# A change to a kernel

A Trainium2 kernel in Tile. Each change is traced through the code before it is run; then its result is given, and at the end why.

## The inputs

From the reference program:

~~~python
D_MODEL = 1024
BATCH = 1
SEQ = 2048
DEPTH = 2
GRID_W = 64
CHUNK = 128
Q_BLOCK = 128
D_A = D_MODEL // 2
H_A = 8
HD_A = D_A // H_A
D_B = D_MODEL // 2
HEAD_DIM = 64
H_B = D_B // HEAD_DIM
KV_HEADS = 2
Q_PER_KV = H_B // KV_HEADS
D_KV = KV_HEADS * HEAD_DIM
ROPE_AXIS_DIM = HEAD_DIM // 2
ROPE_THETA = 10000.0
EPS = 1e-6
SPLITS = (D_A, D_A, D_A, D_B, D_KV, D_KV, D_B)
D_IN = sum(SPLITS)
D_MIX = D_A + D_B
kernel_name = "hybrid_gmlp_axial_gqa_encoder"
_drawn_inputs = setup_inputs
def setup_inputs(seed: int = 0) -> dict:
    key = jax.random.key(seed)
    ks = jax.random.split(key, 12)
    f32 = jnp.float32
    x = jax.random.normal(ks[0], (BATCH, SEQ, D_MODEL), f32)
    w_in = jax.random.normal(ks[1], (DEPTH, D_MODEL, D_IN), f32) * D_MODEL ** -0.5
    w_out = jax.random.normal(ks[2], (DEPTH, D_MIX, D_MODEL), f32) * D_MIX ** -0.5
    pre_g = 1.0 + 0.05 * jax.random.normal(ks[3], (DEPTH, D_MODEL), f32)
    post_g = 1.0 + 0.05 * jax.random.normal(ks[4], (DEPTH, D_MODEL), f32)
    ln_a_g = 1.0 + 0.05 * jax.random.normal(ks[5], (DEPTH, D_A), f32)
    ln_a_b = 0.02 * jax.random.normal(ks[6], (DEPTH, D_A), f32)
    spatial_w = jax.random.normal(ks[7], (DEPTH, H_A, CHUNK, CHUNK), f32) * CHUNK ** -0.5
    spatial_b = 1.0 + 0.05 * jax.random.normal(ks[8], (DEPTH, H_A, CHUNK), f32)
    q_norm_g = 1.0 + 0.05 * jax.random.normal(ks[9], (DEPTH, HEAD_DIM), f32)
    k_norm_g = 1.0 + 0.05 * jax.random.normal(ks[10], (DEPTH, HEAD_DIM), f32)
    return {"x": x, "w_in": w_in, "w_out": w_out, "pre_g": pre_g, "post_g": post_g,
            "ln_a_g": ln_a_g, "ln_a_b": ln_a_b, "spatial_w": spatial_w, "spatial_b": spatial_b,
            "q_norm_g": q_norm_g, "k_norm_g": k_norm_g}
def setup_inputs(seed=0):
    import zlib
    import numpy as np
    out = dict(_drawn_inputs(seed))
    spreads = {}
    factors = {'ln_a_b': 3.579, 'q_norm_g': 8.0, 'k_norm_g': 8.0}
    for name, (base, spread) in spreads.items():
        noise = np.random.default_rng([zlib.crc32(name.encode()), seed]).standard_normal(out[name].shape)
        drawn = base * np.exp(spread * noise) if base else spread * noise
        out[name] = __import__('jax').numpy.asarray(drawn.astype(out[name].dtype))
    for name, factor in factors.items():
        out[name] = (out[name] * factor).astype(out[name].dtype)
    return out
~~~

## The kernel

This version passes the check below. Parts that the changes do not touch are left out, as marked.

~~~python
from contextlib import ExitStack
import concourse.bass as bass
import concourse.tile as tile
from concourse import bass_utils, mybir
from concourse.bass import ds, ts
from concourse.masks import make_identity
from concourse._compat import with_exitstack
F32 = mybir.dt.float32
F32R = mybir.dt.float32r
F16 = mybir.dt.float16
I32 = mybir.dt.int32
AF = mybir.ActivationFunctionType
# ... lines 13 to 15 left out
DRAM = bass.MemoryType.DRAM
P = 128
D = 1024
ND = D // P
GRP = 512
TPG = GRP // P
NH = 8
HD = 64
NKV = 2
EPS = 1e-6
WB = 256
C_U, C_VA, C_GA, C_Q, C_K, C_GB = 0, 512, 1024, 1536, 2048, 2304
RSQRT_MAGIC = float(0x5F3759DF)
# ... lines 29 to 31 left out
NORM_SCALE = -8192.0 / D ** 0.5
@with_exitstack
def encoder(ctx: ExitStack, tc, x, w_in, w_out, pre_g, post_g, ln_a_g, ln_a_b,
            spatial_w, spatial_b, q_norm_g, k_norm_g, rope, out):
    nc = tc.nc
    S = x.shape[1]
# ... lines 38 to 43 stand in the diff
    wp = ctx.enter_context(tc.tile_pool(name="wp", bufs=5))
    fp = ctx.enter_context(tc.tile_pool(name="fp", bufs=12))
    rowp = ctx.enter_context(tc.tile_pool(name="rowp", bufs=5))
    lay = ctx.enter_context(tc.tile_pool(name="lay", bufs=1))
    small = ctx.enter_context(tc.tile_pool(name="small", bufs=2))
    psum = ctx.enter_context(tc.tile_pool(name="psum", bufs=1, space=PSUM))
    dram = ctx.enter_context(tc.tile_pool(name="dram", bufs=1, space=DRAM))
# ... lines 51 to 53 left out
        return wp.tile(shape, dt, name=name, tag="w")
    def f_t(name, n=GRP, dt=F32):
        return fp.tile([P, n], dt, name=name, tag="f")
    def row_t(name, shape=(P, D), dt=F32):
        return rowp.tile(list(shape), dt, name=name, tag="row")
    def ps_t(name):
        return psum.tile([P, GRP], F32, name=name, tag="ps", bufs=8)
# ... lines 61 to 65 left out
            def f(*args, **kw):
                return tc.keep_in_program_order(call(*args, **kw))
            return f
    PE, ACT, DVE, POOL = Pinned(nc.tensor), Pinned(nc.scalar), Pinned(nc.vector), Pinned(nc.gpsimd)
    ident = const.tile([P, P], F32, name="ident")
    make_identity(nc, ident)
    ones1 = const.tile([1, P], F32, name="ones1")
    nc.vector.memset(ones1, 1.0)
    two = const.tile([P, 32], F32, name="two")
    nc.vector.memset(two, 2.0)
    ws_d = dram.tile([P, 2, NH * P], F32, name="ws_d")
    xn_d = [[dram.tile([P, D], F32, name=f"xn_{l}_{t}") for t in range(NT)] for l in range(DEPTH - 1)]
    q_d = [dram.tile([NH, 2, HD, GRP], F32, name=f"q_d{g}") for g in range(NG)]
# ... lines 79 to 84 stand in the diff
        return x[0, t * P:(t + 1) * P, :] if l == 0 else xn_d[l - 1][t]
    def x_dst(l, t):
        return out[0, t * P:(t + 1) * P, :] if l == DEPTH - 1 else xn_d[l][t]
    def rsqrt_steps(ms, n, tag, v):
        y = small.tile([P, n], F32, name="rs_y", tag=f"rs_y{tag}")
        t = small.tile([P, n], F32, name="rs_t", tag=f"rs_t{tag}")
        steps = [lambda: v.tensor_scalar(y.bitcast(I32), ms.bitcast(I32), -0.5, RSQRT_MAGIC, ALU.mult, ALU.add)]
        for _ in range(3):
            steps += [lambda: v.tensor_tensor(t, y, y, ALU.mult),
                      lambda: v.scalar_tensor_tensor(t, t, -0.5, ms, ALU.mult, ALU.mult),
                      lambda: v.scalar_tensor_tensor(y, t, 1.5, y, ALU.add, ALU.mult)]
        return y, steps
    def rsqrt_row_steps(ss, z, tag, v):
        m = small.tile([P, 1], F32, name="rs_m", tag=f"rs_m{tag}")
        t = small.tile([P, 1], F32, name="rs_t", tag=f"rs_t{tag}")
        steps = [lambda: v.tensor_scalar(m, ss[:, 0:1], ss[:, 1:2], D * EPS, ALU.add, ALU.add),
                 lambda: v.tensor_scalar(z.bitcast(I32), m.bitcast(I32), -0.5, RSQRT_MAGIC, ALU.mult, ALU.add)]
        for c in (-3.0, -12.0, -768.0):
            steps += [lambda: v.scalar_tensor_tensor(t, z, z, m, ALU.mult, ALU.mult),
                      lambda c=c: v.scalar_tensor_tensor(z, t, c, z, ALU.add, ALU.mult)]
        return steps
    def rsqrt(ms, n, tag):
        y, steps = rsqrt_steps(ms, n, tag, nc.vector)
        for f in steps:
# ... lines 109 to 112 left out
    class Background:
        def __init__(self):
            self.now = 0
            self.jobs = []
        def add(self, delay, f):
            self.jobs.append((self.now + delay, f))
            self.jobs.sort(key=lambda j: j[0])
        def tick(self):
            self.now += 1
            for _ in range(2):
                if self.jobs and self.jobs[0][0] <= self.now:
                    self.jobs.pop(0)[1]()
        def flush(self):
            while self.jobs:
                self.jobs.pop(0)[1]()
    bg = Background()
    PASSES = ((0, 0), (0, 1), (1, 0))
# ... lines 130 to 135 stand in the diff
            nc.sync.dma_start(self.g_pre, pre_g[self.l].rearrange("(t p) -> p t", p=P))
            self.w_kv = self.split_w(raw)
        def gains(self):
            l = self.l
            self.two = lay.tile([P, 32], F32, name="two_v")
            self.gain_q = lay.tile([P, 2, HD], F32, name="gain_q")
            self.gain_k = lay.tile([P, 2, HD], F32, name="gain_k")
            for gain, src in ((self.gain_k, k_norm_g), (self.gain_q, q_norm_g)):
                nc.sync.dma_start(gain[:, 0, :], src[l].partition_broadcast(P))
                gv = gain[:, 1, :].rearrange("p (a h i) -> p a h i", a=2, h=2)
                sv = src[l].rearrange("(a h i) -> a h i", a=2, h=2)
                for h in range(2):
                    nc.sync.dma_start(gv[:, :, h, :], sv[:, 1 - h, :].partition_broadcast(P))
            nc.vector.tensor_scalar_mul(self.gain_q, self.gain_q, HD ** -0.5)
        def spatial_weights(self):
            l = self.l
            self.lng = lay.tile([P, 4], F32, name="lng")
            nc.sync.dma_start(self.lng, ln_a_g[l].rearrange("(t p) -> p t", p=P))
            self.zbias = lay.tile([P, 4, P], F32, name="zbias")
            wsT = row_t("wsT")
            for hf in range(2):
                raw = f_t("fa")
                nc.sync.dma_start(raw.rearrange("p (g j) -> p g j", g=4),
                                  spatial_w[l, 4 * hf:4 * hf + 4].rearrange("g i j -> i g j"))
                hi = f_t("fh", dt=F32R)
                lo = f_t("fl", dt=F32R)
                def t(hf=hf, raw=raw, hi=hi, lo=lo):
                    ps = ps_t("pt")
                    for g in range(4):
                        PE.transpose(ps[:, g * P:(g + 1) * P], raw[:, g * P:(g + 1) * P], ident)
                    sl = slice(hf * GRP, (hf + 1) * GRP)
                    nc.vector.tensor_copy(wsT[:, sl], ps)
                    nc.scalar.copy(hi, wsT[:, sl])
# ... lines 169 to 175 stand in the diff
            nc.sync.dma_start(sb, spatial_b[l:l + 1].rearrange("o g i -> o (g i)"))
            for c in range(4):
                def b(c=c):
                    ps = ps_t("pt")
                    PE.matmul(ps[:, 0:2 * P], lnb[:, c * P:(c + 1) * P], wsT[:, 2 * c * P:(2 * c + 2) * P],
                              start=True, stop=False)
# ... lines 182 to 188 stand in the diff
            for i, c in enumerate(cols):
                nc.sync.dma_start(raw[:, :, i * n:(i + 1) * n],
                                  w_in[self.l, :, c:c + n].rearrange("(d p) e -> p d e", p=P))
            return raw
        def split_w(self, raw):
            hi = w_t([P, ND, WB], "w_hi")
            lo = w_t([P, ND, WB], "w_lo")
            for d in range(ND):
                g = self.g_pre[:, d:d + 1]
                nc.scalar.activation(hi[:, d], raw[:, d], AF.Copy, scale=g)
                nc.vector.scalar_tensor_tensor(lo[:, d], raw[:, d], g, hi.bitcast(F32)[:, d],
                                               ALU.mult, ALU.subtract)
            return hi, lo
        def hT_jobs(self, g, tail=False):
            hT = [big_t([P, 2, ND // 2, GRP], "hT") for _ in range(2)]
            xs = [None] * TPG
# ... lines 205 to 222 stand in the diff
                        nc.scalar.activation(junk, xt[i], AF.Square, accum_out=parts[:, i:i + 1])
                    z = small.tile([P, 1], F32, name="rs_x", bufs=4)
                    for f in rsqrt_row_steps(parts, z, "x", nc.vector):
                        f()
                    for i in range(2):
                        nc.vector.tensor_scalar(xt[i], xt[i], z, 1.0 / NORM_SCALE, ALU.mult, ALU.mult)
                return f
            def trans(j, q):
                def f():
                    ps = ps_t("pt").rearrange("p (d t) -> p d t", d=4)
                    for d in range(4):
                        PE.transpose(ps[:, d, :], xs[j][q][:, d * P:(d + 1) * P], ident)
                    sl = slice(j * P, (j + 1) * P)
                    act.copy(hT[q][:, 0, :, sl], ps)
                    dve.tensor_tensor(hT[q][:, 1, :, sl], ps, hT[q].bitcast(F32)[:, 0, :, sl], ALU.subtract)
                return f
            return hT, [prep(j) for j in range(TPG)], [trans(j, q) for j in range(TPG) for q in range(2)]
        def proj_tok(self, hT, j, w, ps=None, c0=0):
            if ps is None:
                ps = ps_t("pp")
            n = 0
            for a, b in PASSES:
# ... lines 245 to 248 left out
                bg.tick()
            return ps
        def proj_ch(self, hT, w, c0):
            ps = ps_t("pp")
            n = 0
            for a, b in PASSES:
                for d in range(ND):
# ... lines 256 to 258 left out
                    if n % 4 == 0:
                        bg.tick()
            return ps
        def rope_rows(self, g, gain):
            cs = f_t("fa").rearrange("p (t a d) -> p t a d", t=TPG, a=2)
            nc.sync.dma_start(cs.rearrange("p t a d -> p t (a d)"),
                              rope[g * GRP:(g + 1) * GRP, :].rearrange("(t p) e -> p t e", p=P))
# ... lines 266 to 295 left out
        def do_kv(self, g, banks):
            k_st, k_lo, v_st, _ = self.kv
# ... lines 298 to 304 left out
            for i, kr in enumerate(krs):
                for j in range(2):
# ... lines 307 to 311 left out
                    def trans(t=t, kk=kk):
# ... lines 313 to 321 left out
        def do_q(self, g, banks, b):
            qrs = self.norm_rope([ps.rearrange("p (t h d) -> p t h d", t=2, d=HD) for ps in banks], 4,
                                 self.rope_rows(g, self.gain_q))
            for i, qr in enumerate(qrs):
                def trans(i=i, qr=qr):
# ... lines 327 to 340 left out
        def do_va(self, g, vs, ws):
# ... lines 342 to 349 left out
            for j, vh in enumerate(vs):
                nc.vector.tensor_scalar(vh, vh, mv[:, j, 0:1], rs[:, j:j + 1], ALU.subtract, ALU.mult)
                s = Obj()
                def split(s=s, vh=vh):
# ... lines 354 to 396 left out
        def scale_v(self):
            v_st, v_16 = self.kv[2:]
            v32 = v_st.bitcast(F32).rearrange("p t k d -> p (t k) d")[:, :, 0:HD]
            top = small.tile([P, 2], F32, name="v_top")
            row = small.tile([1, 1], F32, name="v_row")
            e = small.tile([P, 1], F32, name="v_exp")
# ... lines 403 to 405 left out
            def spread():
                ps = ps_t("pt")
                PE.transpose(ps[0:1, 0:P], top[:, 0:1], ident)
                nc.vector.tensor_reduce(row, ps[0:1, 0:P], AX.X, ALU.max)
                self.top = ps_t("pt")
                PE.matmul(self.top[:, 0:1], ones1, row, start=True, stop=True)
            def scale():
                nc.vector.tensor_copy(e, self.top[:, 0:1])
                ei = e.bitcast(I32)
                nc.vector.tensor_scalar(ei, ei, EXP_BITS, None, ALU.bitwise_and)
                nc.vector.tensor_scalar(ei, ei, float(64 << 23), None, ALU.max)
                nc.vector.tensor_scalar(ei, ei, -1.0, V_TOP, ALU.mult, ALU.add)
                nc.vector.tensor_scalar(self.two, two, e, None, ALU.mult)
            def apply(i):
                def f():
                    t = slice(4 * i, 4 * i + 4)
                    v = v_st[:, t].rearrange("p t k d -> p (t k d)")
                    for h in range(2):
                        sl = slice(h * GRP, (h + 1) * GRP)
                        nc.scalar.activation(v[:, sl], v.bitcast(F32)[:, sl], AF.Copy, scale=e)
                    nc.scalar.copy(v_16[:, t], v_st.bitcast(F32)[:, t, :, 0:HD])
                return f
            bg.add(4, spread)
            bg.add(6, scale)
            for i in range(NT // 4):
                bg.add(8 + i, apply(i))
        def run(self, kv, first, last_jobs, first_wo):
            self.kv = kv
            hTs = {0: first}
            halves = [list(range(h, min(h + HALF, NG))) for h in range(0, NG, HALF)]
            w_kv = self.w_kv
# ... lines 437 to 450 stand in the diff
                    if i == len(gs) - 1:
                        w_next = self.split_w(raw)
                        raw = self.load_w([C_VA])
                    self.do_q(g, self.banked(hTs[g], w), 0)
# ... lines 455 to 457 left out
                for i, g in enumerate(gs):
# ... lines 459 to 465 left out
                ws = [row_t("ws", dt=F32R) for _ in range(2)]
# ... lines 467 to 470 left out
                for g in gs:
                    vs = []
                    for j in range(TPG):
                        ps = self.proj_tok(hTs[g], j, w[0])
                        self.proj_tok(hTs[g], j, w[1], ps, WB)
                        v = f_t("fv")
                        nc.scalar.copy(v, ps)
                        vs.append(v)
# ... lines 479 to 481 left out
                if n + 1 < len(halves):
                    blocks.append([C_K])
# ... lines 484 to 486 left out
                for b in range(2):
                    raw = self.load_w(blocks.pop(0))
                    for i, g in enumerate(gs):
# ... lines 490 to 493 left out
                for c in range(4):
                    raw = self.load_w(blocks.pop(0)) if blocks else None
                    for i, g in enumerate(gs):
                        if i == len(gs) - 1 and c == 3 and n + 1 < len(halves):
                            g2 = halves[n + 1][0]
                            hTs[g2], preps, trans = self.hT_jobs(g2)
                            for j in range(TPG):
                                preps[j]()
                            for m, f in enumerate(trans):
                                bg.add(6 + 2 * m, f)
# ... lines 504 to 507 left out
                            hTs[g] = None
                            first_wo()
                        if i == 0 and raw is not None:
                            w_next = self.split_w(raw)
# ... lines 512 to 526 stand in the diff
    N_HI = 4
# ... lines 528 to 541 stand in the diff
            def step(c, hf):
                def f():
                    if hf == 0:
                        step.raw = row_t("wo_raw")
                        nc.sync.dma_start(step.raw, w_out[l, c * P:(c + 1) * P, :])
                    sl = slice(hf * GRP, (hf + 1) * GRP)
                    hi = wo[0][c // 4][:, c % 4, sl]
                    act.copy(hi, step.raw[:, sl])
                    dve.tensor_tensor(wo[1][c // 4][:, c % 4, sl], step.raw[:, sl], hi.bitcast(F32), ALU.subtract)
                return f
            return [step(c, hf) for c in cs for hf in range(2)]
        units = [(qb, h) for qb in range(NG) for h in range(NH)]
        later = {}
        def at(k, f):
            later.setdefault(k, []).append(f)
        state = [Obj() for _ in units]
        pairs = [Obj() for _ in range(len(units) // 2)]
        def load_qm(u):
            qb, h = units[u]
            s = state[u]
            s.qm = f_t("q_m", dt=F32R)
            nc.sync.dma_start(s.qm.bitcast(F32), q_d[qb][h].rearrange("a d t -> (a d) t"))
            s.mx = small.tile([P, TPG, NG], F32, name="mx", bufs=3)
        def load_q(u):
            qb, h = units[u]
            s = state[u]
            s.qs = f_t("q_st", dt=F32R)
            nc.sync.dma_start(s.qs.bitcast(F32), q_d[qb][h].rearrange("a d t -> (a d) t"))
            s.q2 = f_t("q2", dt=F32R)
            nc.sync.dma_start(s.q2.bitcast(F32)[0:HD], q_d[qb][h, 0])
            nc.sync.dma_start(s.q2.bitcast(F32)[HD:HD + 1], m_d[qb][h:h + 1])
        def max_step(u, n, pe, dve):
            s = state[u]
            j, c = n // NG, n % NG
            kv = units[u][1] // (NH // NKV)
            ps = ps_t("pmax")
            pe.matmul(ps, s.qm[:, j * P:(j + 1) * P], k_st[:, kv, c * GRP:(c + 1) * GRP], start=True, stop=True)
            dve.tensor_reduce(s.mx[:, j, c:c + 1], ps, AX.X, ALU.max)
        def max_row(u, dve):
            s = state[u]
            s.m = small.tile([P, TPG], F32, name="m_neg", bufs=3)
            dve.tensor_reduce(s.m, s.mx, AX.X, ALU.max, negate=True)
        def stack_max(u, pe, act):
            s = state[u]
            qb, h = units[u]
            ps = ps_t("t2")
            pe.transpose(ps[0:TPG, 0:P], s.m, ident)
            rows = small.tile([TPG, P], F32R, name="m_rows")
            act.activation(rows, ps[0:TPG, 0:P], AF.Copy, bias=EXP_SHIFT)
            nc.sync.dma_start(m_d[qb][h].rearrange("(t p) -> t p", p=P), rows.bitcast(F32))
        def finish(u, k):
            qb, h = units[u]
            side = h % 2
            s, pr = state[u], pairs[u // 2]
            r, o = slice(side * HD, (side + 1) * HD), slice((1 - side) * HD, (2 - side) * HD)
            def half():
                if side == 0:
                    pr.o = f_t("o_pair")
                ACT.copy(pr.o[r], s.po[o])
            def whole():
                DVE.tensor_tensor(pr.o[r], s.po[r], pr.o[r], ALU.add)
            def den():
                s.pd = ps_t("pd")
                if u + 1 == len(units):
# ... lines 606 to 612 left out
            def den_rows():
                ACT.copy(s.acc_s[:, 0:P], s.pd[:, 0:P])
            def den_t():
                s.pd = ps_t("pd")
                PE.transpose(s.pd[:, 0:P], s.acc_s[:, 0:P], ident)
            def rden():
                s.rd = small.tile([P, TPG], F32, name="rden")
                DVE.reciprocal(s.rd, s.pd[:, 0:TPG] if u + 1 == len(units) else s.pd[:, 0:P:32])
# ... lines 621 to 638 stand in the diff
                    PE.transpose(pr.pg[:, j * P:(j + 1) * P], pr.gb[:, j, :], ident)
            def mul():
                DVE.tensor_tensor(pr.o, pr.pg, pr.o, ALU.mult)
            def split():
# ... lines 643 to 658 stand in the diff
            seq = []
            for j in range(TPG):
                s = Obj()
                def load(s=s, j=j):
                    s.y = w_t([P, ND, 2, P], "y_t")
                    nc.sync.dma_start(s.y.bitcast(F32)[:, 0:4], y_d[NG - 1][:, 0:4, :, j * P:(j + 1) * P])
                    s.o = row_t("o_t")
                def mm(n, c, a, b, hf, s=s):
                    def f():
                        if n == 0:
                            s.ps = ps_t("pout")
                        PE.matmul(s.ps, s.y[:, c, a, :], wo[b][0][:, c, hf * GRP:(hf + 1) * GRP],
                                  start=(n == 0), stop=(n == 11))
                    return f
                def evac(hf, s=s, j=j):
                    def f():
                        ACT.copy(s.o[:, hf * GRP:(hf + 1) * GRP], s.ps)
                        if hf == 1:
                            nc.sync.dma_start(a_d[j], s.o)
                    return f
                body = []
                for hf in range(2):
                    mms = [(c, a, b) for c in range(4) for a, b in PASSES]
                    body += [mm(n, *m, hf) for n, m in enumerate(mms)] + [evac(hf)]
                seq.append((load, body))
            order = [seq[0][0]] + [lambda: None] * 4
            for j in range(TPG):
                if j + 1 < TPG:
                    order.append(seq[j + 1][0])
                order += seq[j][1]
            return order
        def product(s, lhs, c, b, hf, start, stop):
            PE.matmul(s.ps[hf], lhs, wo[b][c // 4][:, c % 4, hf * GRP:(hf + 1) * GRP], start=start, stop=stop)
        def out_steps(qb):
            loads, bodies = [], []
            for j in range(TPG):
# ... lines 695 to 697 left out
                def load(s=s, j=j):
                    s.y = w_t([P, ND, 2, P], "y_t")
                    for cs in (slice(0, 4), slice(4, ND)):
                        nc.sync.dma_start(s.y.bitcast(F32)[:, cs], y_d[qb][:, cs, :, j * P:(j + 1) * P])
                def begin(s=s, t=t):
# ... lines 703 to 705 left out
                    s.ss = small.tile([P, 2], F32, name="ss_o", bufs=4)
                def mm(n, c, a, b, s, hf):
                    def f():
                        if n == 0:
                            s.ps[hf] = ps_t("pout")
                        product(s, s.y[:, c, a, :], c, b, hf, n == 0, n == 3 * ND - 1)
                    return f
                def evac(s, hf, t):
                    def f():
                        ACT.copy(s.o[:, hf * GRP:(hf + 1) * GRP], s.ps[hf])
                        ACT.activation(s.ps[hf], s.ps[hf], AF.Square, accum_out=s.ss[:, hf:hf + 1])
                        if hf == 1:
                            post_queue.extend(post_steps(s, t))
# ... lines 719 to 731 left out
        def last_steps():
# ... lines 733 to 736 left out
                def f():
                    y = w_t([P, ND, 2, P], "y_t").rearrange("p c a t -> p (c a t)")[:, 0:3 * 4 * P]
                    y = y.rearrange("p (c a t) -> p c a t", c=3, a=2)
                    nc.sync.dma_start(y.bitcast(F32), y_d[qb][:, 4:ND - 1, :, i * 2 * P:(i + 1) * 2 * P])
                    for k in range(2):
                        s = tiles[2 * i + k]
                        s.y = y[:, :, :, k * P:(k + 1) * P]
                        s.ps = [None, None]
                return f
            def load_part(i):
                def f():
                    while post_queue:
                        post_queue.pop(0)()
                    for j in (2 * i, 2 * i + 1):
                        tiles[j].o = row_t("o_t")
                        nc.sync.dma_start(tiles[j].o, a_d[j])
                        tiles[j].ss = small.tile([P, 2], F32, name="ss_o", bufs=4)
                return f
            def load_x(i):
                def f():
                    x = w_t([P, 2, D], "x_w", F32)
                    for k in range(2):
                        tiles[2 * i + k].x = x[:, k]
                        nc.sync.dma_start(x[:, k], x_src(l, qb * TPG + 2 * i + k))
                return f
            def mm(s, hf, n, c, a, b, stop):
                def f():
                    if n == 0:
                        s.ps[hf] = ps_t("pout")
                    product(s, s.y[:, c - 4, a, :], c, b, hf, n == 0, stop)
                return f
            def rest(s, j, hf):
                def f():
                    if j >= held:
                        s.ps[hf] = ps_t("pout")
                    for n, (a, b) in enumerate(PASSES):
                        product(s, last_y[a][:, j * P:(j + 1) * P], ND - 1, b, hf, n == 0 and j >= held, n == 2)
                return f
            def add(s, hf):
                def f():
                    o = s.o[:, hf * GRP:(hf + 1) * GRP]
                    DVE.tensor_tensor(o, s.ps[hf], o, ALU.add)
                return f
            def square(s, hf):
                def f():
                    ACT.activation(s.ps[hf], s.o[:, hf * GRP:(hf + 1) * GRP], AF.Square,
                                   accum_out=s.ss[:, hf:hf + 1])
                return f
            def post(i):
                def f():
                    both = [post_steps(tiles[j], qb * TPG + j, last=True) for j in (2 * i, 2 * i + 1)]
                    for pair in zip(*both):
                        post_queue.extend(pair)
                return f
            seq = []
            for j, s in enumerate(tiles):
                for hf in range(2):
                    mms = [(c, a, b) for c in range(4, ND - 1) for a, b in PASSES]
                    seq += [mm(s, hf, n, *m, j >= held and n == 8) for n, m in enumerate(mms)]
                    if j >= held:
                        seq.append(add(s, hf))
                    if j == 0:
                        seq.append([load_y(1), load_part(1)][hf])
            seq.append(load_part(0))
            seq += [None, load_x(0), load_x(1)]
            for j, s in enumerate(tiles):
                for hf in range(2):
                    seq += [rest(s, j, hf), add(s, hf), square(s, hf)]
                if j % 2 == 1:
                    seq.append(post(j // 2))
            return load_y(0), seq
        def post_steps(s, t, last=False):
            z = small.tile([P, 1], F32, name="rs_o", bufs=4)
            def gain(i):
                sl = slice(i * WB, (i + 1) * WB)
                return lambda: POOL.tensor_tensor(s.o[:, sl], s.o[:, sl], g_post[:, sl], ALU.mult)
            def add(hf):
# ... lines 814 to 825 stand in the diff
        fill_to = NH * NT
        pre = min(PRE, len(units) - 2)
        steps = TPG * NG
        base = min(MAX_0, pre * NT - 2 * NT)
        span = ((len(units) - 1) * NT - 16 - base) // (len(units) - pre)
        def before():
            n0 = 0
            for u in range(pre):
                bg.add(max(n0 - 10, 0), lambda u=u: load_qm(u))
                for n in range(steps):
                    bg.add(n0 + 4 + n, lambda u=u, n=n: max_step(u, n, PE, nc.vector))
                bg.add(n0 + steps + 6, lambda u=u: max_row(u, nc.vector))
                bg.add(n0 + steps + 8, lambda u=u: stack_max(u, PE, nc.scalar))
                n0 += steps
            bg.add(n0 + 4, lambda: load_q(0))
# ... lines 841 to 846 stand in the diff
        his = w_t([P, N_HI, GRP], "p_hi")
        fs = w_t([P, N_F, GRP], "p_f", F32)
        los = w_t([P, N_LO, GRP], "p_lo", F16)
        def p_hi(k):
            return his[:, k % N_HI]
# ... lines 852 to 855 left out
        for n, f in enumerate(wout_steps(range(4, ND), ACT, DVE)):
            at(12 + 12 * n, f)
        at(1, lambda: fill.extend(part_steps()))
        for u in range(1, len(units)):
            at(u * NT - 10, lambda u=u: load_q(u))
        for u in range(pre, len(units)):
            k0 = base + (u - pre) * span
            if k0 >= 8:
                at(k0 - 8, lambda u=u: load_qm(u))
            for n in range(steps):
                at(k0 + n * span // steps, lambda u=u, n=n: max_step(u, n, PE, DVE))
            at(k0 + span + 1, lambda u=u: max_row(u, DVE))
            at(k0 + span + 3, lambda u=u: stack_max(u, PE, ACT))
        def load_gb(u):
            qb, h = units[u]
            pairs[u // 2].gb = f_t("gb").rearrange("p (t e) -> p t e", t=TPG)
            nc.sync.dma_start(pairs[u // 2].gb, gb_d[qb][:, :, (h // 2) * P:(h // 2 + 1) * P])
        def pop_fill(n):
            for _ in range(n):
                if fill and fill[0] is None:
                    if not last_y:
                        return
                    fill.pop(0)
                if fill:
                    fill.pop(0)()
        def weight(k):
            return 2 if k >= total - 2 * NT else 1
        end = total + LAG_LO
        def sub_lo(k, engine):
            engine.tensor_tensor(p_lo(k), p_f(k), p_hi(k).bitcast(F32), ALU.subtract)
        def dve_share(k):
            n = SHARE_0 if k < NH * NT else SHARE
            return k * n // 100 != (k + 1) * n // 100
        def begin_last():
            nonlocal fill_to
            assert not fill
# ... lines 892 to 900 stand in the diff
                kv = units[u][1] // (NH // NKV)
                if i == 0 and units[u][1] % 2 == 0:
                    load_gb(u)
                ss = slice(i * P, (i + 1) * P)
                sp = ps_t("sp")
                PE.matmul(sp, k_st[:, kv, ss], s.qs, start=True, stop=False)
                PE.matmul(sp, k_lo[0:HD + 1, kv, ss], s.q2[0:HD + 1], start=False, stop=True)
                ACT.activation(p_hi(k), sp, AF.Exp)
                ACT.activation(p_f(k), sp, AF.Exp)
                if not dve_share(k):
                    sub_lo(k, POOL)
            for _ in range(2):
                if post_queue:
                    post_queue.pop(0)()
            kb = k - 1
            if 0 <= kb < total:
                u, i = kb // NT, kb % NT
                s = state[u]
                if i == 1:
                    s.acc = f_t("acc") if ACC_SBUF else ps_t("acc")
                    DVE.tensor_tensor(s.acc, p_f(kb - 1), p_f(kb), ALU.add)
                elif 1 < i < NT - 1:
                    DVE.tensor_tensor(s.acc, s.acc, p_f(kb), ALU.add)
                elif i == NT - 1:
                    s.acc_s = f_t("acc_s")
                    DVE.tensor_tensor(s.acc_s, s.acc, p_f(kb), ALU.add)
            if 0 <= kb < total and dve_share(kb):
                sub_lo(kb, DVE)
# ... lines 929 to 935 stand in the diff
            kb = k - LAG
            if 0 <= kb < total:
                u, i = kb // NT, kb % NT
                s = state[u]
                kv = units[u][1] // (NH // NKV)
                if i == 0:
                    s.po = ps_t("po")
                PE.matmul(s.po, v_st[:, i, kv, :], p_hi(kb), start=(i == 0), stop=False)
            kb = k - LAG_LO
            if 0 <= kb < total:
                u, i = kb // NT, kb % NT
                s = state[u]
                kv = units[u][1] // (NH // NKV)
                if i % BATCH == BATCH - 1:
                    for n in range(i - BATCH + 1, i + 1):
                        half = slice(n % 2 * HD, (n % 2 + 1) * HD)
                        PE.matmul(s.po[half], v_16[:, n, kv, :], p_lo(kb - i + n), start=False, stop=(n >= NT - 2))
                if i == NT - 1:
                    finish(u, k + 1)
                    if units[u][1] == NH - 1 and u + 1 < len(units):
                        fill_to = min(k + 10 + NH * NT, total - LAST_0)
                        at(k + 16, lambda qb=units[u][0]: fill.extend(out_steps(qb)))
        assert not later
# ... lines 959 to 990 stand in the diff
            pass
_INS = ['x', 'w_in', 'w_out', 'pre_g', 'post_g', 'ln_a_g', 'ln_a_b', 'spatial_w', 'spatial_b',
        'q_norm_g', 'k_norm_g']
def _rope_table(seq):
# ... lines 995 to 998 left out
    for p in (pos // 64, pos % 64):
        ang = p.astype(np.float32)[:, None] * inv[None, :]
        parts.append((np.cos(ang), np.sin(ang)))
# ... lines 1002 to 1004 left out
def kernel(**inputs):
# ... lines 1006 to 1014 left out
    given.append(("rope", _rope_table(shape[1])))
    for name, a in given:
        arrays[f"in_{name}_dram"] = a
        args.append(nc.dram_tensor(f"in_{name}_dram", a.shape, _mybir.dt.from_np(a.dtype), kind="ExternalInput").ap())
    args.append(nc.dram_tensor("out_0_dram", shape, _mybir.dt.float32, kind="ExternalOutput").ap())
# ... lines 1020 to 1023 left out
~~~

## The check

Each version is built for the chip and then run in the instruction-level simulator with its race detector on. The run must end, and the outputs must be finite and agree with the reference within bounds. A version can fail by a data race, a semaphore race, a deadlock, NaN or inf, wrong values, a read of memory that it has not written, or a refusal by the build. The simulator fills memory that was never written with NaN and refuses most reads of bytes that still belong to an earlier tile. Tile gives a tile its slot at its first write; tiles of one tag take their slots in the order in which the code first writes them, while other ready work may be reordered; a deadlock over slots is found when the kernel is built.

## Change 1, to the kernel above

~~~diff
--- before.py
+++ after.py
@@ -38,6 +38,7 @@
     DEPTH = w_in.shape[0]
     NT = S // P
     NG = S // GRP
+    HN = 2
     HALF = min(2, NG)
     const = ctx.enter_context(tc.tile_pool(name="const", bufs=1))
     big = ctx.enter_context(tc.tile_pool(name="big", bufs=7))
@@ -79,6 +80,7 @@
     m_d = [dram.tile([NH, GRP], F32, name=f"m_d{g}") for g in range(NG)]
     gb_d = [dram.tile([P, TPG, NH * HD], F32, name=f"gb_d{g}") for g in range(NG)]
     y_d = [dram.tile([P, ND, 2, GRP], F32, name=f"y_d{g}") for g in range(NG)]
+    h_d = [dram.tile([P, D], F32, name=f"h_d{t}") for t in range(HN * TPG)]
     a_d = [dram.tile([P, D], F32, name=f"a_d{j}") for j in range(TPG)]
     z_d = [dram.tile([P, 4, GRP], F32, name=f"z_d{g}") for g in range(NG)]
     def x_src(l, t):
@@ -130,6 +132,7 @@
     class Project:
         def __init__(self, l):
             self.l = l
+            self.stores = []
         def begin(self):
             self.g_pre = lay.tile([P, ND], F32, name="g_pre", bufs=2)
             raw = self.load_w([C_K])
@@ -169,7 +172,7 @@
                     nc.gpsimd.tensor_tensor(lo, wsT[:, sl], hi.bitcast(F32), ALU.subtract)
                     nc.sync.dma_start(ws_d[:, 0, sl], hi.bitcast(F32))
                     nc.sync.dma_start(ws_d[:, 1, sl], lo.bitcast(F32))
-                bg.add(8 + 4 * hf, t)
+                bg.add(WS + WT * hf, t)
             lnb = f_t("fb")
             nc.sync.dma_start(lnb, ln_a_b[l].partition_broadcast(P))
             sb = row_t("sb_row", (1, D))
@@ -182,7 +185,7 @@
                     PE.matmul(ps[:, 0:2 * P], ones1, sb[:, 2 * c * P:(2 * c + 2) * P], start=False, stop=True)
                     nc.vector.tensor_copy(self.zbias[0:HD, c, :], ps[0:HD, 0:P])
                     nc.vector.tensor_copy(self.zbias[HD:P, c, :], ps[HD:P, P:2 * P])
-                bg.add(16 + 2 * c, b)
+                bg.add(WS + 2 * WT + 4 + 2 * c, b)
         def load_w(self, cols):
             raw = w_t([P, ND, WB], "w_raw", F32)
             n = WB // len(cols)
@@ -205,18 +208,16 @@
             act, dve = (ACT, DVE) if tail else (nc.scalar, nc.vector)
             def prep(j):
                 def f():
-                    if tail:
-                        xt = [f_t("x_h") for _ in range(2)]
-                    else:
-                        row = row_t("x_t")
-                        xt = [row[:, 0:GRP], row[:, GRP:D]]
-                    xs[j] = xt
-                    src = x_src(self.l, g * TPG + j)
-                    if tail:
+                    done = self.l > 0 and g < HN
+                    src = h_d[g * TPG + j] if done else x_src(self.l, g * TPG + j)
+                    if done:
+                        xs[j] = xt = [f_t("x_h") for _ in range(2)]
                         for i in range(2):
                             nc.sync.dma_start(xt[i], src[:, i * GRP:(i + 1) * GRP])
-                    else:
-                        nc.sync.dma_start(row, src)
+                        return
+                    row = row_t("x_t")
+                    xs[j] = xt = [row[:, 0:GRP], row[:, GRP:D]]
+                    nc.sync.dma_start(row, src)
                     junk = ps_t("sq")
                     parts = small.tile([P, 2], F32, name="ss_x", bufs=4)
                     for i in range(2):
@@ -437,14 +438,22 @@
             for n, gs in enumerate(halves):
                 if len(gs) > 1:
                     hTs[gs[1]], preps, trans = self.hT_jobs(gs[1])
-                    for f in preps:
-                        f()
+                    late = self.l == 0 and n == 0
+                    for j, f in enumerate(preps):
+                        if late:
+                            bg.add(SC + SD * j, f)
+                        else:
+                            f()
                     for m, f in enumerate(trans):
-                        bg.add(T_DELAY + 3 * m // 2, f)
+                        bg.add((SE if late else T_DELAY) + 3 * m // 2, f)
                 if n == 0:
                     self.gains()
                 w = self.split_w(self.load_w([C_Q]))
                 for i, g in enumerate(gs):
+                    if i == ST:
+                        for f in self.stores:
+                            f()
+                        self.stores = []
                     if i == len(gs) - 1:
                         raw = self.load_w([C_Q + WB])
                     self.do_kv(g, self.banked(hTs[g], w_kv))
@@ -512,15 +521,15 @@
                     w = w_next
                 w_kv = w
                 bg.flush()
-    KK_DELAY = 12
-    Q_DELAY = 12
+    KK_DELAY = 18
+    Q_DELAY = 16
     PRE = 8
     MAX_0 = 0
     SHARE_0 = 10
     SHARE = 10
     BEFORE = 2
     T_DELAY = 9
-    VA_DELAY = 5
+    VA_DELAY = 9
     LAG = 3
     LAG_LO = 3
     BATCH = 4
@@ -528,14 +537,33 @@
     N_F = 4
     N_LO = 8
     ACC_SBUF = 1
-    LAST_0 = 7
-    LAST_1 = 8
+    LAST_0 = 5
+    LAST_1 = 12
+    LP_A = 4
+    LP_B = 5
+    LP_C = 20
+    ST = 0
+    WS = 12
+    WT = 2
+    SF = 0
+    SG = 2
+    SA = 1
+    SB = 3
+    SC = 8
+    SD = 1
+    SE = 13
+    TA = 1
+    TB = 6
+    TC = 2
+    TD = 3
+    TE = 2
+    TF = 2
+    TG = 100
+    TH = 0
     def attend(l, kv, nxt):
         k_st, k_lo, v_st, v_16 = kv
-        g_post = row_t("g_post")
-        nc.sync.dma_start(g_post, post_g[l].partition_broadcast(P))
-        nc.gpsimd.tensor_scalar_mul(g_post, g_post, 1.0 / NORM_SCALE)
         wo = [[], []]
+        g_post = None
         def wout_steps(cs, act, dve):
             for b in range(2):
                 wo[b].append(big_t([P, ND // 2, D], "wo"))
@@ -621,18 +649,6 @@
             def gate():
                 gv = pr.gb[:, :, r]
                 DVE.tensor_tensor(gv, gv, s.rd.unsqueeze(2).broadcast_to([P, TPG, HD]), ALU.mult)
-            at(k, half)
-            at(k, whole)
-            at(k + 3, den)
-            d = 0
-            if u + 1 < len(units):
-                at(k + 4, den_rows)
-                at(k + 6, den_t)
-                d = 3
-            at(k + 4 + d, rden)
-            at(k + 5 + d, gate)
-            if side == 0:
-                return
             def gate_t():
                 pr.pg = ps_t("pg")
                 for j in range(TPG):
@@ -643,16 +659,29 @@
                 y_hi = f_t("y_hi", dt=F32R)
                 y_lo = f_t("y_lo", dt=F32R)
                 ACT.copy(y_hi, pr.o)
-                POOL.tensor_tensor(y_lo, pr.o, y_hi.bitcast(F32), ALU.subtract)
+                (DVE if u + 1 == len(units) else POOL).tensor_tensor(y_lo, pr.o, y_hi.bitcast(F32), ALU.subtract)
                 if (qb, h) == units[-1]:
                     last_y.extend([y_hi, y_lo])
                     return
                 c = 4 + h // 2
                 nc.sync.dma_start(y_d[qb][:, c, 0], y_hi.bitcast(F32))
                 nc.sync.dma_start(y_d[qb][:, c, 1], y_lo.bitcast(F32))
-            at(k + 8 + d, gate_t)
-            at(k + 9 + d, mul)
-            at(k + 10 + d, split)
+            if u + 1 == len(units):
+                for n, f in ((0, den), (1, rden), (1, gate), (1, half), (1, whole), (2, gate_t), (2, mul), (2, split)):
+                    at(k + n, f)
+                return
+            at(k, half)
+            at(k, whole)
+            at(k + 3, den)
+            at(k + 4, den_rows)
+            at(k + 6, den_t)
+            at(k + 7, rden)
+            at(k + 8, gate)
+            if side == 0:
+                return
+            at(k + 11, gate_t)
+            at(k + 12, mul)
+            at(k + 13, split)
         post_queue = []
         last_y = []
         def part_steps():
@@ -814,12 +843,28 @@
                 def f():
                     sl = slice(hf * GRP, (hf + 1) * GRP)
                     DVE.scalar_tensor_tensor(s.o[:, sl], s.o[:, sl], z, s.x[:, sl], ALU.mult, ALU.add)
-                    if last:
+                    if last and nxt is None:
                         nc.sync.dma_start(x_dst(l, t)[:, sl], s.o[:, sl])
                 return f
             steps = [gain(i) for i in range(D // WB)] + rsqrt_row_steps(s.ss, z, "o", DVE) + [add(0), add(1)]
+            def store():
+                nc.sync.dma_start(x_dst(l, t), s.o)
             if not last:
-                steps.append(lambda: nc.sync.dma_start(x_dst(l, t), s.o))
+                steps.append(store)
+            elif nxt is not None:
+                nxt.stores.append(store)
+            if nxt is not None and t < HN * TPG:
+                ss = small.tile([P, 2], F32, name="ss_o", bufs=4)
+                zh = small.tile([P, 1], F32, name="rs_o", bufs=4)
+                def square(hf):
+                    sl = slice(hf * GRP, (hf + 1) * GRP)
+                    return lambda: ACT.activation(s.x[:, sl], s.o[:, sl], AF.Square, accum_out=ss[:, hf:hf + 1])
+                def scale(hf):
+                    sl = slice(hf * GRP, (hf + 1) * GRP)
+                    return lambda: DVE.tensor_scalar(s.x[:, sl], s.o[:, sl], zh, 1.0 / NORM_SCALE,
+                                                     ALU.mult, ALU.mult)
+                steps += [square(0), square(1)] + rsqrt_row_steps(ss, zh, "o", DVE) + [scale(0), scale(1)]
+                steps.append(lambda: nc.sync.dma_start(h_d[t], s.x))
             return steps
         total = len(units) * NT
         fill = []
@@ -841,6 +886,10 @@
             if base < 8:
                 bg.add(n0 + 4, lambda: load_qm(pre))
         def first_wo():
+            nonlocal g_post
+            g_post = row_t("g_post")
+            nc.sync.dma_start(g_post, post_g[l].partition_broadcast(P))
+            nc.scalar.mul(g_post, g_post, 1.0 / NORM_SCALE)
             for f in wout_steps(range(4), nc.scalar, nc.vector):
                 f()
         yield before, first_wo
@@ -892,9 +941,11 @@
             fill.extend(last)
             fill_to = end + LAST_1
         load, last = last_steps()
+        if nxt is not None:
+            at(end + TD, nxt.begin)
         at(total - LAST_0 - 7, load)
         at(total - LAST_0, begin_last)
-        for k in range(end + 12):
+        for k in range(end + 4):
             if k < total:
                 u, i = k // NT, k % NT
                 s = state[u]
@@ -929,7 +980,7 @@
             for f in later.pop(k, []):
                 f()
             if k >= end:
-                pop_fill(6)
+                pop_fill((LP_A, LP_B, LP_C)[min(k - end, 2)])
             elif fill:
                 room = sum(weight(q) for q in range(k, max(k + 1, fill_to)))
                 pop_fill(-(-len(fill) * weight(k) // room))
@@ -959,32 +1010,42 @@
         if nxt is not None:
             nxt.first, preps, trans = nxt.hT_jobs(0, True)
             for j in range(TPG):
-                bg.add(2 + 2 * j, preps[j])
-                bg.add(12 + 7 * j, trans[2 * j])
-                bg.add(14 + 7 * j, trans[2 * j + 1])
-            bg.add(4, nxt.begin)
+                bg.add(TA + j, preps[j])
+                bg.add(TB + 2 * TC * j, trans[2 * j])
+                bg.add(TB + 2 * TC * j + TC, trans[2 * j + 1])
         n = 0
-        while fill or post_queue:
+        while fill:
             pop_fill(1)
             n += 1
-            if n % 4 == 0:
+            if n % TE == 0:
                 bg.tick()
-            for _ in range(2):
+            for _ in range(TF):
+                if post_queue and len(fill) < TG:
+                    post_queue.pop(0)()
+        while bg.jobs:
+            bg.tick()
+            for _ in range(TH):
                 if post_queue:
                     post_queue.pop(0)()
+        while post_queue:
+            post_queue.pop(0)()
         bg.flush()
     layers = [Project(l) for l in range(DEPTH)]
     layers[0].first, preps, trans = layers[0].hT_jobs(0)
     for j in range(TPG):
         preps[j]()
-        if j == 1:
+        if j == SF:
             layers[0].begin()
-    for f in trans:
-        f()
+        if j == SG:
+            for f in trans[:2]:
+                f()
+    for m, f in enumerate(trans[2:]):
+        bg.add(SA + SB * (m // 2) , f)
     for l in range(DEPTH):
         kv = [big_t([P, NKV, S], "k_st"), big_t([P, NKV, S], "k_lo"), big_t([P, NT, NKV, 2 * HD], "v_st")]
         kv.append(lay.tile([P, NT, NKV, HD], F16, name="v_16"))
-        nc.gpsimd.memset(kv[1].bitcast(F32)[HD:HD + 1], 1.0)
+        nc.sync.dma_start(kv[1].bitcast(F32)[HD:HD + 1].rearrange("p k (n i) -> p (k n) i", i=P),
+                          ones1.unsqueeze(1).broadcast_to([1, NKV * S // P, P]))
         att = attend(l, kv, layers[l + 1] if l + 1 < DEPTH else None)
         layers[l].run(kv, layers[l].first, *next(att))
         for _ in att:
~~~

### Trace

1. Hunks in order.
- `HN = 2`; DRAM tiles `h_d[0..7]`, [128, 1024] fp32; list `self.stores`.
- Spatial jobs move to delays 12, 14 and 20, 22, 24, 26.
- `prep`: layer 1, groups 0 and 1, loads `h_d` into two "f" tiles and returns; other cases use one "row" tile.
- `run`: layer 0 group 1 preps go to ticks 8..11, transposes to 13..23; deferred stores run at `i == 0`.
- Delay constants change; `g_post` moves into `first_wo`, scaled on ScalarE.
- `finish`: a short schedule for the last unit, `y_lo` on DVE there.
- `post_steps`: deferred store, new norm chain (tags `ss_o`, `rs_o`, `rs_mo`, `rs_to`) into `s.x`, then `h_d[t]`.
- `nxt.begin` at `end + 3`; loop bound `end + 4`; new tail drain.
- Start-up: six group 0 transposes become `bg` jobs.
- The ones row of `k_lo` comes from an SBUF-to-SBUF DMA, not a memset.

2. Start-up transposes. Is `hT` of token tile j written in trace order before its projection reads it? `trans[:2]` covers j=0 at once. The jobs sit at 1,1 (j=1), 4,4 (j=2), 7,7 (j=3), and `tick` runs two jobs. In `proj_tok`, `bg.tick()` is indented inside `for a, b in PASSES`, three ticks per call. Tile 1 starts after tick 3, tile 2 after tick 6, tile 3 after tick 9, each behind its writer. `banked` is left out; the count takes one `proj_tok` per tile in order.

3. Late group 1. Preps at 8, 9, 10, 11; transposes at `13 + 3*m//2` = 13, 14, 16, 17, 19, 20, 22, 23, each after its prep has set `xs[j]`. `do_kv(0)` and `do_q(0)` share one loop trip: 12 + 12 = 24 ticks before group 1 is first read. Rows: group 0's four are fully read by tick 7, and `g_post` no longer holds one, so four of five slots serve group 1.

4. Spatial jobs. `b(0)` at 20 reads `wsT`, written at 12 and 14; the gap is six ticks.

5. `h_d` writer and reader. NT=16, NG=4, total=512, end=515. `t < 8` selects `out_steps(0)` and `(1)`, queued after units 7 and 15. The readers are `hT_jobs(0, True)` after the loop and `hT_jobs(1)` in layer 1, so `nc.sync.dma_start(h_d[t], s.x)` is traced first for all eight tiles. Tiles 12..15 of `last_steps` skip the chain, so the shared `x_w` tile is never overwritten.

6. Values of the chain. Order: `add(0), add(1)`, store, `square(0), square(1)`, eight rsqrt steps, `scale(0), scale(1)`, DMA. `square` writes `s.x` as scratch after `add` has read it, and `scale` rewrites both halves from `s.o` with `zh, 1.0 / NORM_SCALE`. That is the arithmetic of `prep` on the same rows, with both columns of `ss` written before step one reads them. The queue holds 28 steps, two per k, so 14 k per tile against about 30 k between tiles. At most three `ss_o` tiles of four are live, and `rs_mo` is used serially within its two slots. The allocation of `s.x` in `begin` is left out.

7. Deferred stores. `post(i)` appends the stores of tiles 12..15; `while post_queue` drains every `add` before `attend` returns. The stores are traced in layer 1 at `n == 0, i == 0`. `xn_d[0][12..15]` is first read by `hT_jobs(3)` at n=1. Four rows stay held meanwhile, but group 1 of layer 1 takes "f" tiles, and the stores wait only on the adds, so no cycle forms. For the last layer `last and nxt is None` keeps the half stores into `out`.

8. `later` keys and the loop bound. Unit 31 has kb=511 at k=514, so `finish(31, 515)` posts 515, 516, 517; `nxt.begin` is at 518; `range(519)` pops 518, and `assert not later` holds. Unit 30 posts 499..507. Data order for unit 31: `acc_s` is written at k=512, `den` at 515, then `rden`, `gate`, `half`, `whole` (into `pr.o`, made at 499), then `gate_t`, `mul`, `split`. `split` fills `last_y` at 517 before that trip's `pop_fill`. `y_lo` on DVE has two SBUF inputs, both from partition 0.

9. `LAST_0 = 5`. `load` at 500 reads `y_d[3][:, 4:7]`; column 6 comes from unit 29's `split` at 483 + 13 = 496. `fill_to = min(386+138, 507) = 507`; at k=506 `room` equals `weight(506)`, so the whole fill pops, and `assert not fill` at 507 is met.

10. "w" slots (5) at `nxt.begin`. The last list has 108 entries; trips 507..514 pop about 48, then 4, 5, 20, about 77 before k=518. `his`, `fs`, `los` are last read by k=514, and the first `y` is finished by entry 40. Live: second `y`, `raw`, `hi`, `lo`. `load_x(0)` takes the fifth slot; `load_x(1)` takes that of the second `y`, whose matmuls precede it and need nothing from `begin`.

11. "big" and "f" slots. Layer 0: hT0 ×2, `k_lo`, hT1 ×2, `k_st`, `v_st` = 7 of 7. In the tail, the first transpose runs at tick 6, after the last score matmul frees `k_st` and `k_lo`. "f": eight `x_h` plus two `last_y` = 10 of 12. In layer 1 eight more `x_h` are loaded after the tail jobs have run, and drain at ticks 9..19. What `norm_rope` holds beside them, with the longer `KK_DELAY` and `Q_DELAY`, is in lines left out; `held` likewise.

12. `g_post`. `first_wo` appends to `wo`, indexed `c // 4`, so it runs once per layer, before the attention loop. `gain` reads the name when its lambda runs, after the `nonlocal` assignment. The in-place `nc.scalar.mul` on SBUF fp32 follows the DMA through tile tracking. Rows in the last part: `g_post` + 4 `o_t` = 5 of 5.

13. The ones DMA. Destination [1, 2, 2048] on partition 64 becomes [1, 32, 128], 4096 distinct elements, steps inside the partition; source [1, 32, 128] with step 0 in the middle and 512 contiguous bytes last. The Trainium skill, "DMA: Bandwidth & Descriptors", forbids naming a destination element twice, allows a repeating source, and asks for GpSimd only on a cast; both sides here are fp32. `ones1` is set at the top by `nc.vector.memset(ones1, 1.0)`. The score matmul reads `k_lo[0:HD + 1]` much later in the trace.

14. Weighing. No printed line gives a read before its write, a wrong value or a slot cycle; the remaining exposure is slot pressure in "f" and PSUM inside omitted lines, which would show as a build-time deadlock. The riskiest new access is the projection's read of `hT` behind the deferred start-up transposes, closed by `bg.add(SA + SB * (m // 2) , f)` against three ticks per `proj_tok`. The forecast is a pass.

Verdict before the run: it passes the check (chance of passing: 80 in 100).

### Result

The version passed the check.

## Why change 1 passed

A near version deadlocked:

~~~text
DeadlockException: Deadlock detected!
Tile x_t_298 (needed by I-299, InstDMACopy from kernel.py::220) is waiting for a slot of tag 'row' of pool 'rowp' (bufs=5); all of that tag's slots are held by x_t_160, x_t_201, x_t_220, x_t_260, x_t_279.
Tile gain_k_15548 (needed by I-15549, InstDMACopy from kernel.py::147) is waiting for a slot of tag 'gain_k' (without tag= or offset=, a tile's tag is its name) of pool 'lay' (bufs=1); all of that tag's slots are held by gain_k_338.
[cut]
~~~

From that version to this one:

~~~diff
--- before.py
+++ after.py
@@ -173,5 +173,5 @@
                     nc.sync.dma_start(ws_d[:, 0, sl], hi.bitcast(F32))
                     nc.sync.dma_start(ws_d[:, 1, sl], lo.bitcast(F32))
-                bg.add(8 + 4 * hf, t)
+                bg.add(WS + WT * hf, t)
             lnb = f_t("fb")
             nc.sync.dma_start(lnb, ln_a_b[l].partition_broadcast(P))
@@ -186,5 +186,5 @@
                     nc.vector.tensor_copy(self.zbias[0:HD, c, :], ps[0:HD, 0:P])
                     nc.vector.tensor_copy(self.zbias[HD:P, c, :], ps[HD:P, P:2 * P])
-                bg.add(16 + 2 * c, b)
+                bg.add(WS + 2 * WT + 4 + 2 * c, b)
         def load_w(self, cols):
             raw = w_t([P, ND, WB], "w_raw", F32)
@@ -439,8 +439,12 @@
                 if len(gs) > 1:
                     hTs[gs[1]], preps, trans = self.hT_jobs(gs[1])
-                    for f in preps:
-                        f()
+                    late = self.l == 0 and n == 0
+                    for j, f in enumerate(preps):
+                        if late:
+                            bg.add(SC + SD * j, f)
+                        else:
+                            f()
                     for m, f in enumerate(trans):
-                        bg.add(T_DELAY + 3 * m // 2, f)
+                        bg.add((SE if late else T_DELAY) + 3 * m // 2, f)
                 if n == 0:
                     self.gains()
@@ -518,6 +522,6 @@
                 w_kv = w
                 bg.flush()
-    KK_DELAY = 12
-    Q_DELAY = 12
+    KK_DELAY = 18
+    Q_DELAY = 16
     PRE = 8
     MAX_0 = 0
@@ -525,6 +529,6 @@
     SHARE = 10
     BEFORE = 2
-    T_DELAY = 12
-    VA_DELAY = 5
+    T_DELAY = 9
+    VA_DELAY = 9
     LAG = 3
     LAG_LO = 3
@@ -540,6 +544,13 @@
     LP_C = 20
     ST = 0
-    SA = 2
+    WS = 12
+    WT = 2
+    SF = 0
+    SG = 2
+    SA = 1
     SB = 3
+    SC = 8
+    SD = 1
+    SE = 13
     TA = 1
     TB = 6
@@ -1024,8 +1035,9 @@
     for j in range(TPG):
         preps[j]()
-        if j == 1:
+        if j == SF:
             layers[0].begin()
-    for f in trans[:2]:
-        f()
+        if j == SG:
+            for f in trans[:2]:
+                f()
     for m, f in enumerate(trans[2:]):
         bg.add(SA + SB * (m // 2) , f)
~~~

The tightest place is the tag "row" (`bufs=5`) at start-up in layer 0, now that six group 0 transposes are background jobs. Each prep takes one `x_t` row, which is freed only after both of its transposes have read it.

The near version ran `for f in preps: f()` for group 1 at the head of `run`, when only `trans[:2]` was in the trace. Group 0 then held three unread rows and group 1 asked for four, seven against five slots. The message fits: `x_t_298` waits for a "row" slot held by five `x_t` tiles. The lines shown do not name the closing edge, but the code gives one: the `junk = ps_t("sq")` of the stalled prep comes before the `ps_t("pt")` of the deferred transposes, both have the tag "ps", and tiles of one tag are first written in code order, so the transposes wait for the prep that waits for their rows. The `gain_k` wait is likely downstream of that.

The rule is the checker's: slots of one tag are given at first write, in code order, and a slot cycle is found at the build. The earlier kernel had the same immediate preps, protected by `for f in trans: f()` running all eight transposes before `run`.

Here `bg.add(SC + SD * j, f)` puts the preps at ticks 8 to 11, after group 0's transposes at 1, 1, 4, 4, 7, 7. The pass says nothing about the chip.

The trace in hindsight. Step 3 decided it: preps at 8 to 11 follow the last group 0 transposes at tick 7. Step 9 stands on recount: at k=506 `room` and `weight(506)` are both 2, so `pop_fill(-(-len(fill) * weight(k) // room))` pops `len(fill)` entries and empties the list. Step 13 is too narrow in "asks for GpSimd only on a cast": the page also sends accumulating and indirect DMAs there, but this DMA is neither. No number changes. Steps 2 and 3 rested on the omitted `banked`; step 3's row count left out `wsT` and `sb_row`, whose call site is not printed. Steps 6, 10 and 11 rested on omitted lines or estimates. The pass settles the "f" and PSUM slot doubts for the build.

To carry over. When the readers of pooled tiles are deferred into background jobs, count the tag's unread tiles at each later first write in code order against `bufs`, and check that the next group's loads are traced after the jobs that free their slots.
